# A change to a kernel

A Trainium2 kernel in Tile. Each change is traced through the code before it is run; then its result is given, and at the end why.

## The inputs

From the reference program:

~~~python
D_MODEL = 1024
BATCH = 1
SEQ = 256
DEPTH = 2
CHUNK = 64
Q_BLOCK = 128
HEAD_DIM = 64
N_HEADS_SB = 8
N_HEADS_DIFF = 4
N_HEADS_CHUNK = D_MODEL // HEAD_DIM
D_SB = N_HEADS_SB * HEAD_DIM
D_DIFF = N_HEADS_DIFF * 2 * HEAD_DIM
D_MIX = D_SB + D_DIFF
D_IN_EVEN = 3 * D_SB + 3 * D_DIFF
ROPE_THETA = 500000.0
ROT_DIM = HEAD_DIM // 4
LEFT_CHUNKS = 8
BAND = (LEFT_CHUNKS + 1) * CHUNK
REL_CLIP = 128
N_REL = 2 * REL_CLIP + 1
D_FF_DENSE = 2816
N_EXPERTS = 8
TOP_K = 2
D_FF_EXPERT = 3584
RMS_EPS = 1e-6
N_EVEN = (DEPTH + 1) // 2
N_ODD = DEPTH // 2
kernel_name = 'hybrid_stickbreak_diff_chunkband_moe_trunk'
F32 = jnp.float32
~~~

The reference program's inputs, by name, type and shape:

~~~text
x: float32 [1, 256, 1024]
positions: int32 [1, 256]
ev_attn_norm: float32 [1, 1024]
ev_w_in: float32 [1, 1024, 3072]
ev_q_norm: float32 [1, 64]
ev_k_norm: float32 [1, 64]
ev_lambda_q1: float32 [1, 64]
ev_lambda_k1: float32 [1, 64]
ev_lambda_q2: float32 [1, 64]
ev_lambda_k2: float32 [1, 64]
ev_subln: float32 [1, 128]
ev_w_out: float32 [1, 1024, 1024]
ev_ffn_norm: float32 [1, 1024]
ev_w_gate: float32 [1, 1024, 2816]
ev_w_up: float32 [1, 1024, 2816]
ev_w_down: float32 [1, 2816, 1024]
od_attn_norm: float32 [1, 1024]
od_w_qkv: float32 [1, 1024, 3072]
od_q_norm: float32 [1, 64]
od_k_norm: float32 [1, 64]
od_rel_bias: float32 [1, 16, 257]
od_w_out: float32 [1, 1024, 1024]
od_ffn_norm: float32 [1, 1024]
od_router: float32 [1, 1024, 8]
od_we_gate: float32 [1, 8, 1024, 3584]
od_we_up: float32 [1, 8, 1024, 3584]
od_we_down: float32 [1, 8, 3584, 1024]
~~~

## The kernel

This version passes the check below. Parts that the changes do not touch are left out, as marked.

~~~python
import math
from collections import deque
from contextlib import ExitStack, contextmanager
import concourse.bass as bass
import concourse.tile as tile
from concourse import mybir
from concourse._compat import with_exitstack
F32 = mybir.dt.float32
F32R = mybir.dt.float32r
BF = mybir.dt.bfloat16
I32 = mybir.dt.int32
U32 = mybir.dt.uint32
AF = mybir.ActivationFunctionType
OP = mybir.AluOpType
AX = mybir.AxisListType
EngineType = mybir.EngineType
P = 128
D = 1024
S = 256
T = S // P
KB = D // P
HD = 64
N_DF = 4
FFD = 2816
NE = 8
FFE = 3584
EPS = 1e-6
THETA = 500000.0
ROT = 16
NEG = -1.0e38
LAM_INIT = 0.8 - 0.6 * math.exp(-0.3 * 0)
CAP = 128
REL_W = 384
SCALE = HD ** -0.5
C_GA0, C_GF0, C_GA1, C_GF1, C_HG, C_DG, C_FREQ, C_RG, C_LAM, C_SUB, C_END = 0, 8, 16, 24, 32, 34, 36, 44, 76, 332, 460
RAW_A, RAW_B, SPLIT = 7, 7, 5
@with_exitstack
def kernel_body(ctx: ExitStack, tc: tile.TileContext, A: dict, out: bass.AP):
    nc = tc.nc
    consts = ctx.enter_context(tc.tile_pool(name="consts", bufs=1))
    raws = ctx.enter_context(tc.tile_pool(name="raws", bufs=RAW_A))
    wsp = ctx.enter_context(tc.tile_pool(name="wsp", bufs=SPLIT))
    sm = ctx.enter_context(tc.tile_pool(name="sm", bufs=2))
    wide = ctx.enter_context(tc.tile_pool(name="wide", bufs=1))
    psm = ctx.enter_context(tc.tile_pool(name="psm", bufs=2, space=bass.MemoryType.PSUM))
    def mm(o, lhsT, rhs, start, stop):
        nc.tensor.matmul(o, lhsT, rhs, start=start, stop=stop, skip_group_check=True)
    def act_set(name):
        return tc.keep_in_program_order(nc.scalar.preload_act_table_set(name)).ins
    def bank(tag):
        return psm.tile([P, 512], F32, name=tag)
    z_at = [0]
    def ztile():
        z_at[0] += 1
        return bank("za" if z_at[0] % 2 else "zb")
    ring = deque([(raws, "raw")] * RAW_A)
    def raw_tile():
        pool, tag = ring[0]
        ring.rotate(-1)
        return pool.tile([P, 4, 512], F32, name=tag)
    def load_cols(segs, pieces=1):
        raw = []
        for k in range(0, KB, 4):
            r = raw_tile()
            s = 4 // pieces
            for i in range(0, 4, s):
                o = 0
                for w, c0, n in segs:
                    nc.sync.dma_start(r[:, i:i + s, o:o + n],
                                      w[(k + i) * P:(k + i + s) * P, c0:c0 + n].rearrange("(kb p) c -> p kb c", p=P))
                    o += n
            raw.append(r)
        return raw
    def load_rows(w, r0, nr):
        raw = []
        for k in range(0, nr, 2):
            r = raw_tile()
            nc.sync.dma_start(r.rearrange("p (f h) c -> p f (h c)", h=2),
                              w[r0 + k * P:r0 + (k + 2) * P, :].rearrange("(f p) c -> p f c", p=P))
            raw.append(r)
        return raw
    def load_halves(w, r0):
        raw = []
        for h in range(2):
            r = raw_tile()
            for i in range(0, 4, 2):
                nc.sync.dma_start(r[:, i:i + 2], w[r0 + i * P:r0 + (i + 2) * P, h * 512:(h + 1) * 512]
                                  .rearrange("(f p) c -> p f c", p=P))
            raw.append(r)
        return raw
    class Blocks:
        def __init__(self, raw):
            self.raw = raw
            self.parts = {}
        def ready(self, i, step=2):
            if i not in self.parts:
                r = self.raw[i // 2][:, 2 * (i % 2):2 * (i % 2) + 2]
                hi = wsp.tile([P, 2, 512], F32R, name="whi")
                lo = wsp.tile([P, 2, 512], F32R, name="wlo")
                for b in range(0, 2, step):
                    s = slice(b, b + step)
                    nc.scalar.activation(hi[:, s], r[:, s], AF.Copy)
                    nc.vector.tensor_tensor(lo[:, s], r[:, s], hi[:, s].bitcast(F32), op=OP.subtract)
                self.parts[i] = hi, lo
        def all(self):
            for i in range(2 * len(self.raw)):
                self.ready(i)
            return self
        def __getitem__(self, b):
            self.ready(b // 2)
            hi, lo = self.parts[b // 2]
            return hi[:, b % 2], lo[:, b % 2]
    class Feed:
        def __init__(self, loads):
            self.loads, self.raw, self.parts, self.at = iter(loads), [], [], 0
        def fill(self, n):
            while len(self.parts) <= n:
                if not self.raw:
                    load = next(self.loads, None)
                    if load is None:
                        return
                    self.raw = [r[:, i:i + 2] for r in load() for i in (0, 2)]
                r = self.raw.pop(0)
                hi = wsp.tile([P, 2, 512], F32R, name="whi")
                lo = wsp.tile([P, 2, 512], F32R, name="wlo")
                nc.scalar.activation(hi, r, AF.Copy)
                nc.vector.tensor_tensor(lo, r, hi.bitcast(F32), op=OP.subtract)
                self.parts.append([(hi[:, i], lo[:, i]) for i in range(2)])
        def take(self, ahead=SPLIT - 1):
            self.fill(self.at + ahead)
            self.at += 1
            return self.parts[self.at - 1]
    @contextmanager
    def in_order():
        bb = nc.cur_bb
        before = bb.bb.instructions[-1] if bb.bb.instructions else None
        yield
        assert nc.cur_bb is bb
        traced = bb.bb.instructions
        start = next((k + 1 for k in reversed(range(len(traced))) if traced[k] is before), 0)
        last = {}
        for i in traced[start:]:
            if i.engine in (EngineType.PE, EngineType.Activation, EngineType.DVE):
                if i.engine in last:
                    tc.add_manual_dep(i, last[i.engine], mybir.DependencyInfo(
                        mybir.DependencyClass.NoSync, mybir.DependencyReason.DATA), reason="in order")
                last[i.engine] = i.name
    def mm3(o, xx, wb, start, stop):
        (xh, xl), (wh, wl) = xx, wb
        mm(o, xh, wh, start, False)
        mm(o, xl, wh, False, False)
        mm(o, xh, wl, False, stop)
    w_in, w_out = A["ev_w_in"][0], A["ev_w_out"][0]
    x = consts.tile([P, T, D], F32, name="x")
    cst = consts.tile([P, C_LAM], F32, name="cst")
    posr = consts.tile([P, T], I32, name="posr")
# ... lines 157 to 160 left out
    def load_x(a, b):
        nc.sync.dma_start(x[:, :, a:b], A["x"][:, a:b].rearrange("(t p) c -> p t c", p=P))
    def load_first(a, b):
        nc.sync.dma_start(first[a // 4][:, a % 4:(b - 1) % 4 + 1],
                          w_in[a * P:b * P, 1536:2048].rearrange("(kb p) c -> p kb c", p=P))
# ... lines 166 to 173 left out
    wr16 = consts.tile([P, KB, 2 * NE], F32R, name="wr16")
    ident = consts.tile([P, P], F32, name="ident")
    nc.gpsimd.memset(ident, 1.0)
    nc.gpsimd.affine_select(ident, ident, pattern=[[1, P]], compare_op=OP.is_equal, fill=0.0,
                            base=0, channel_multiplier=-1)
    def rstd_of(ss, n, w, scale=1.0, name="ry"):
        a = sm.tile([P, T * 8], F32, name="ra")[:, :w]
        y = sm.tile([P, T * 8], F32, name=name)[:, :w]
        u = sm.tile([P, T * 8], F32, name="ru")[:, :w]
        nc.vector.tensor_scalar(a, ss, 1.0 / n, EPS, op0=OP.mult, op1=OP.add)
        nc.scalar.activation(u, a, AF.Ln)
        nc.scalar.activation(y, u, AF.Exp, scale=-0.5)
        nc.vector.tensor_tensor(u, y, y, op=OP.mult)
        nc.vector.tensor_tensor(u, u, a, op=OP.mult)
        nc.vector.tensor_scalar(u, u, -0.5 * scale, 1.5 * scale, op0=OP.mult, op1=OP.add)
        nc.vector.tensor_tensor(y, y, u, op=OP.mult)
        return y
    def split_from(hi, lo, src):
        nc.scalar.activation(hi, src, AF.Copy)
        nc.vector.tensor_tensor(lo, src, hi.bitcast(F32), op=OP.subtract)
    class Norm:
        def __init__(self, gcol):
            self.hT = [wide.tile([P, KB, S], F32R, name="hT" + s) for s in "hl"]
            self.ss = sm.tile([P, T, 2], F32, name="xss")
            self.gcol = gcol
# ... lines 199 to 211 left out
        def squares(self, h, pool, tag, bufs=1):
            for t in range(T):
                sq = pool.tile([P, 512], F32, name="xsq", tag=tag, bufs=bufs)
                nc.scalar.activation(sq, x[:, t, h * 512:h * 512 + 512], AF.Square, accum_out=self.ss[:, t, h:h + 1])
        def rstd(self):
            ss = sm.tile([P, T], F32, name="xs")
            nc.vector.tensor_tensor(ss, self.ss[:, :, 0], self.ss[:, :, 1], op=OP.add)
            self.rx = rstd_of(ss, D, T, name="rx")
        def __getitem__(self, i):
            t, kb = i
            return self.hT[0][:, kb, t * P:(t + 1) * P], self.hT[1][:, kb, t * P:(t + 1) * P]
    def trans_split(src, nkb, parts):
        for kb in range(0, nkb, 2):
            pt = bank("tr").rearrange("p (b s) -> p b s", b=2)
            for b in range(2):
                for t in range(T):
                    nc.tensor.transpose(pt[:, b, t * P:(t + 1) * P], src[:, t, (kb + b) * P:(kb + b + 1) * P], ident)
            split_from(parts[0][:, kb:kb + 2], parts[1][:, kb:kb + 2], pt)
    def trans_keep(src, dst, scale):
        for b in range(0, 4, 2):
            pt = bank("tr").rearrange("p (b s) -> p b s", b=2)
            for i in range(2):
                for t in range(T):
                    nc.tensor.transpose(pt[:, i, t * P:(t + 1) * P], src[:, t, (b + i) * P:(b + i + 1) * P], ident)
            nc.scalar.activation(dst[:, b:b + 2, :], pt, AF.Copy, scale=scale)
    LOW, HIGH = range(0, KB // 2), range(KB // 2, KB)
    def products(norm, wb, plan=None, tag="mm"):
        o = [bank(tag) for _ in range(T)]
        for step in plan or [(t, range(KB)) for t in range(T)]:
            if callable(step):
                step()
            else:
                t, kbs = step
                for kb in kbs:
                    mm3(o[t], norm[t, kb], wb[kb], kb == 0, kb == KB - 1)
        return o
    def head_start(norm):
        return [(0, LOW), lambda: norm.turn(HIGH), (1, LOW), (0, HIGH), (1, HIGH)]
    def rows_half(acc, h, aT, wb, fs, start, stop):
        for i, (fa, fw) in enumerate(fs):
            for t in range(T):
                ts = slice(t * P, (t + 1) * P)
                mm3(acc[h][t], (aT[0][:, fa, ts], aT[1][:, fa, ts]), wb[2 * fw + h], start and i == 0,
                    stop and i == len(fs) - 1)
    def residual(acc, h):
        for t in range(T):
            s = slice(h * 512, h * 512 + 512)
            nc.vector.tensor_tensor(x[:, t, s], x[:, t, s], acc[h][t], op=OP.add)
    def last_rows(acc, aT, wb, nf, norm, junk):
        fs = [(f, f) for f in range(nf)]
        rows_half(acc, 0, aT, wb, fs, False, True)
        residual(acc, 0)
        norm = norm()
        rows_half(acc, 1, aT, wb, fs[:nf // 2], False, False)
        norm.turn(LOW)
        rows_half(acc, 1, aT, wb, fs[nf // 2:], False, True)
        norm.squares(0, *junk)
        residual(acc, 1)
        return norm
    def show(n):
        if A.get("stop") == n:
            for t in range(T):
                nc.sync.dma_start(out[t * P:(t + 1) * P, :], x[:, t, :])
        return A.get("stop") == n
    SEG = ((0, P), (P, S))
    def oT_tiles():
        return [wide.tile([P, KB, S], F32R, name="oT" + s) for s in "hl"]
    def four(oT, i):
        return [o[:, 4 * i:4 * i + 4] for o in oT]
    oT = oT_tiles()
    with ExitStack() as ph:
        act = ph.enter_context(tc.tile_pool(name="act0", bufs=1, reuse_waits="tile"))
        norm = Norm(C_GA0)
        def consts_late():
            lv = late[:, 0:256].rearrange("p (a d) -> p a d", d=HD)
            lp = act.tile([P, 2, HD], F32, name="lp")
            ls = act.tile([P, 2], F32, name="ls")
            for i in range(2):
                nc.vector.tensor_tensor(lp[:, i, :], lv[:, 2 * i, :], lv[:, 2 * i + 1, :], op=OP.mult)
            nc.vector.tensor_reduce(ls, lp, axis=AX.X, op=OP.add)
            nc.scalar.activation(ls, ls, AF.Exp)
            nlam = act.tile([P, 1], F32, name="nlam")
            nc.vector.tensor_tensor(nlam, ls[:, 1:2], ls[:, 0:1], op=OP.subtract)
            nc.vector.tensor_scalar(nlam, nlam, -LAM_INIT, None, op0=OP.add)
            subg = act.tile([P, 2 * HD], F32, name="subg")
            nc.vector.tensor_scalar(subg, late[:, C_SUB - C_LAM:C_SUB - C_LAM + 2 * HD], 1.0 - LAM_INIT, None, op0=OP.mult)
            return nlam, subg
        def keep(o, dst):
            for t in range(T):
                nc.vector.tensor_scalar(dst[:, t], o[t], norm.rx[:, t:t + 1], None, op0=OP.mult)
        def head_squares(o):
            ss = sm.tile([P, T, 8], F32, name="hss")
            for t in range(T):
                sq = act.tile([P, 512], F32, name="hsq", tag="sq")
                nc.scalar.activation(sq, o[t], AF.Square, scale=norm.rx[:, t:t + 1])
                nc.vector.tensor_reduce(ss[:, t], sq.rearrange("p (h d) -> p h d", d=HD), axis=AX.X, op=OP.add)
            return ss.rearrange("p t h -> p (t h)")
        dq = act.tile([P, 2, T, 512], F32, name="dq", tag="n8")
        def diff_prep(o, m, r):
# ... lines 311 to 314 left out
            rp = act.tile([P, 4, T, 8, 8], F32, name="rp", tag="e", bufs=2)
# ... lines 316 to 318 left out
            nc.vector.tensor_tensor(rp[:, 3], x1, s1, op=OP.mult)
            nc.vector.tensor_tensor(x1, rp[:, 0], rp[:, 1], op=OP.subtract)
            nc.vector.tensor_tensor(x2, rp[:, 2], rp[:, 3], op=OP.add)
            if m:
                nc.vector.tensor_tensor(d4, d4, r.rearrange("p (t h) -> p t h", t=T)[:, :, :, None]
                                        .to_broadcast([P, T, 8, HD]), op=OP.mult)
        dqT = act.tile([P, 4, S], F32, name="dqT")
        dkT = act.tile([P, 4, S], F32, name="dkT")
        qT = act.tile([P, 4, S], F32, name="qT")
        kT = act.tile([P, 4, S], F32, name="kT")
        def diff_scores(hh):
            zs = [ztile() for _ in range(2)]
            for m in range(2):
                ps = slice(m * HD, m * HD + HD)
                mm(zs[m][:, 0:P], dqT[ps, hh, 0:P], dkT[ps, hh, 0:P], True, False)
            for m in range(2):
                ps = slice(m * HD, m * HD + HD)
                mm(zs[m][:, P:384], dqT[ps, hh, P:S], dkT[ps, hh, :], False, False)
            for m in range(2):
                mm(zs[m][:, 0:384], identb, cmask, False, True)
            mx = sm.tile([P, 2, T], F32, name="mx", bufs=4)
            sums = sm.tile([P, 2, T], F32, name="sums", bufs=4)
            e = act.tile([P, 2, 384], F32, name="e", bufs=2)
            for m in range(2):
                for t, (a, w) in enumerate(SEG):
                    nc.vector.tensor_reduce(mx[:, m, t:t + 1], zs[m][:, a:a + w], axis=AX.X, op=OP.max, negate=True)
                rm = rq[:, :, 2 * hh + m]
                nc.vector.tensor_tensor(mx[:, m], mx[:, m], rm, op=OP.mult)
                for t, (a, w) in enumerate(SEG):
                    nc.scalar.activation(e[:, m, a:a + w], zs[m][:, a:a + w], AF.Exp, bias=mx[:, m, t:t + 1],
                                         scale=rm[:, t:t + 1], accum_out=sums[:, m, t:t + 1])
            nc.vector.reciprocal(sums, sums)
            nc.vector.tensor_scalar(sums[:, 1], sums[:, 1], nlam, None, op0=OP.mult)
            for t, (a, n) in enumerate(SEG):
                nc.vector.tensor_scalar(e[:, 0, a:a + n], e[:, 0, a:a + n], sums[:, 0, t:t + 1], None, op0=OP.mult)
                nc.vector.scalar_tensor_tensor(e[:, 0, a:a + n], e[:, 1, a:a + n], sums[:, 1, t:t + 1], e[:, 0, a:a + n],
                                               op0=OP.mult, op1=OP.add)
            pt = bank("tr")
            for b in range(3):
                nc.tensor.transpose(pt[:, b * P:(b + 1) * P], e[:, 0, b * P:(b + 1) * P], ident)
            wT = act.tile([P, 384], F32, name="dwT", tag="w384", bufs=9)
            nc.scalar.activation(wT, pt[:, :384], AF.Copy)
            return wT
        od = act.tile([P, T, 512], F32, name="od", tag="n4")
        oss = act.tile([P, T, N_DF], F32, name="oss")
        def diff_out(hh, wT):
            ov = bank("tr")
            c = slice(hh * P, hh * P + P)
            mm(ov[:, 0:P], wT[:, 0:P], vd[:, 0, c], True, True)
            mm(ov[:, P:S], wT[:, P:2 * P], vd[:, 0, c], True, False)
            mm(ov[:, P:S], wT[:, 2 * P:384], vd[:, 1, c], False, True)
            nc.vector.tensor_copy(od[:, :, c], ov[:, :S].rearrange("p (t c) -> p t c", t=T))
            for t in range(T):
                osq = act.tile([P, P], F32, name="osq", tag="sq")
                nc.scalar.activation(osq, ov[:, t * P:(t + 1) * P], AF.Square, accum_out=oss[:, t, hh:hh + 1])
        def diff_norm():
            r = rstd_of(oss.rearrange("p t h -> p (t h)"), P, T * N_DF).rearrange("p (t h) -> p t h", t=T)
            for t in range(T):
                for hh in range(N_DF):
                    c = slice(hh * P, hh * P + P)
                    nc.vector.scalar_tensor_tensor(od[:, t, c], od[:, t, c], r[:, t, hh:hh + 1], subg,
                                                   op0=OP.mult, op1=OP.mult)
        def stick_scores(h):
            hp, ps = h // 2, slice((h % 2) * HD, (h % 2) * HD + HD)
            z = ztile()
            mm(z[:, 0:S], kT[ps, hp, 0:P], qT[ps, hp, :], True, False)
            mm(z[:, S:384], kT[ps, hp, P:S], qT[ps, hp, P:S], False, False)
            mm(z[:, 0:384], identb, smask, False, True)
            zv = z[:, 0:384]
            e = act.tile([P, 384], F32, name="se", bufs=2)
            nc.scalar.activation(e, zv, AF.Abs)
            nc.scalar.activation(e, e, AF.Exp, scale=-1.0)
            nc.scalar.activation(e, e, AF.Ln, bias=1.0)
            nc.vector.scalar_tensor_tensor(e, zv, 0.0, e, op0=OP.max, op1=OP.add)
            mm(z[:, 0:384], suf, e, False, False)
            mm(z[:, P:S], negones, e[:, S:384], False, True)
            w = act.tile([P, 384], F32, name="sw", tag="w384", bufs=9)
            nc.scalar.activation(w, zv, AF.Exp)
            return w
        def stick_out(hp, ws):
            ov = bank("tr")
            for kb, (a, b) in enumerate(((0, S), (S, 384))):
                for j in range(2):
                    c = slice((2 * hp + j) * HD, (2 * hp + j + 1) * HD)
                    mm(ov[j * HD:(j + 1) * HD, kb * P:S], vs[:, kb, c], ws[j][:, a:b], kb == 0, kb == 1)
            split_from(oT[0][:, hp], oT[1][:, hp], ov[:, :S])
        with in_order():
            wb = Blocks(first)
            warm = act.tile([P, 512], BF, name="warm", tag="sq")
# ... lines 408 to 417 left out
            o = products(norm, wb, [
                (0, one[0]), (1, one[0]), (0, one[1]), (1, one[1]), lambda: wb.ready(2), (0, pairs[1]),
                lambda: turned.append(norm.turn(HIGH)), lambda: wb.ready(3), (1, pairs[1]), (0, pairs[2]), (1, pairs[2]),
                (0, pairs[3]), (1, pairs[3])])
            norm.squares(0, act, "sq")
            norm.squares(1, act, "sq")
        cmask = act.tile([P, 384], BF, name="cmask")
        nc.vector.memset(cmask, 0.0)
        nc.vector.memset(cmask[0:64, 64:128], NEG)
        nc.vector.memset(cmask[0:64, 320:384], NEG)
        smask = act.tile([P, 384], BF, name="smask")
        nc.gpsimd.memset(smask, 0.0)
        nc.gpsimd.affine_select(smask[:, 0:S], smask[:, 0:S], pattern=[[1, S]], compare_op=OP.is_gt, fill=NEG,
                                base=0, channel_multiplier=-1)
        nc.gpsimd.affine_select(smask[:, S:384], smask[:, S:384], pattern=[[1, P]], compare_op=OP.is_gt,
                                fill=NEG, base=0, channel_multiplier=-1)
        suf = act.tile([P, P], F32, name="suf")
        nc.gpsimd.memset(suf, -1.0)
        nc.gpsimd.affine_select(suf, suf, pattern=[[-1, P]], compare_op=OP.is_ge, fill=0.0, base=0,
                                channel_multiplier=1)
        negones = act.tile([P, P], F32, name="negones")
        nc.gpsimd.memset(negones, -1.0)
        identb = act.tile([P, P], BF, name="identb")
        nc.gpsimd.tensor_copy(identb, ident)
        late = act.tile([P, C_END - C_LAM], F32, name="late")
        nc.sync.dma_start(late, A["small"][:, C_LAM:])
        with tc.issue_after(turned[0]):
            posf = act.tile([P, T], F32, name="posf")
            nc.vector.tensor_copy(posf, posr)
            ang = act.tile([P, T, 8], F32, name="ang")
# ... lines 448 to 452 left out
            for nm, sh in (("cos", 0.25), ("sin", 0.0)):
                kf = act.tile([P, T, 8], F32, name="kf")
                ki = act.tile([P, T, 8], I32, name="ki")
                r = act.tile([P, T, 8], F32, name="rr")
                nc.vector.tensor_scalar(kf, ang, 1.0 / (2.0 * math.pi), sh, op0=OP.mult, op1=OP.add)
                nc.vector.tensor_copy(ki, kf)
                nc.vector.tensor_copy(kf, ki)
                nc.vector.scalar_tensor_tensor(r, kf, -C1, ang, op0=OP.mult, op1=OP.add)
                nc.vector.scalar_tensor_tensor(r, kf, -C2, r, op0=OP.mult, op1=OP.add)
                if sh:
                    nc.vector.tensor_scalar(r, r, 0.5 * math.pi, None, op0=OP.add)
                nc.vector.tensor_scalar(r, r, math.pi, -math.pi, op0=OP.min, op1=OP.max)
                cs[nm] = act.tile([P, T, 8], F32, name=nm)
                tc.keep_in_program_order(nc.scalar.activation(cs[nm], r, AF.Sin))
        logs = act_set("natural_log_exp_and_others")
        rot = act.tile([P, 2, 4, T, 8], F32, name="rot")
# ... lines 469 to 472 left out
        dg = act.tile([P, 2], F32, name="dg")
# ... lines 474 to 484 left out
        qn = act.tile([P, T, 512], F32, name="qn", tag="n4")
# ... lines 486 to 490 left out
        kn = act.tile([P, T, 512], F32, name="kn", tag="n4")
        wTs = [diff_scores(hh) for hh in range(2)]
        o = products(norm, Blocks(load_cols([(w_in, 512, 512)])))
        keep(o, kn)
        trans_keep(kn, kT, 1.0)
        wTs += [diff_scores(hh) for hh in range(2, N_DF)]
        sws = [stick_scores(h) for h in range(2)]
        vv = act.tile([P, 2, T, 512], F32, name="vv", tag="n8")
        vd, vs = vv[:, 0], vv[:, 1]
        o = products(norm, Blocks(load_cols([(w_in, 2560, 512)])))
        keep(o, vd)
        for hh in range(N_DF):
            diff_out(hh, wTs[hh])
        sws += [stick_scores(h) for h in range(2, 5)]
        diff_norm()
        o = products(norm, Blocks(load_cols([(w_in, 1024, 512)])))
        keep(o, vs)
        trans_split(od, 4, four(oT, 1))
        sws += [stick_scores(h) for h in range(5, 8)]
        acc = [[bank("mm") for _ in range(T)], [bank("za") for _ in range(T)]]
        for hp in range(4):
            stick_out(hp, sws[2 * hp:2 * hp + 2])
        wb = Blocks(load_rows(w_out, 512, 4))
        for h in range(2):
            rows_half(acc, h, four(oT, 1), wb, [(f, f) for f in range(4)], True, False)
        norm = last_rows(acc, four(oT, 0), Blocks(load_rows(w_out, 0, 4)), 4, lambda: Norm(C_GF0), (act, "sq"))
    if show(0):
        return
    with ExitStack() as ph:
        act = ph.enter_context(tc.tile_pool(name="act1", bufs=1, reuse_waits="tile"))
        wg, wu, wd = A["ev_w_gate"][0], A["ev_w_up"][0], A["ev_w_down"][0]
        acc = [[bank("za" if h else "zb") for t in range(T)] for h in range(2)]
        chunks = [(0, 256)] + [(c, 512) for c in range(256, FFD, 512)]
        def gate_up(c0, n, plan=None):
            a = act.tile([P, T, 512], F32, name="a", bufs=2)
            if n == 512:
                gb = Blocks(load_cols([(wg, c0, 512)]))
            else:
                gb = Blocks(load_cols([(wg, c0, n), (wu, c0, n)]))
            g = products(norm, gb, plan)
            if plan:
# ... lines 532 to 537 left out
            if n == 512:
                us = products(norm, Blocks(load_cols([(wu, c0, 512)])))
            for t in range(T):
                nc.vector.scalar_tensor_tensor(a[:, t, :n], us[t], norm.rx[:, t:t + 1], a[:, t, :n],
                                               op0=OP.mult, op1=OP.mult)
            aT = [act.tile([P, 4, S], F32R, name="aT" + s, bufs=2) for s in "hl"]
# ... lines 544 to 546 left out
        for c0, n in chunks:
            aT = gate_up(c0, n, None if c0 else head_start(norm))
            if pend:
                p0, pn, pT = pend
                wb = Blocks(load_rows(wd, p0, pn // P))
                for h in range(2):
                    rows_half(acc, h, pT, wb, [(f, f) for f in range(pn // P)], p0 == 0, False)
            pend = (c0, n, aT)
        act_set("natural_log_exp_and_others")
        norm = last_rows(acc, pend[2], Blocks(load_rows(wd, pend[0], 4)), 4, lambda: Norm(C_GA1), (act, "a", 2))
    if show(1):
        return
    w_qkv, w_out = A["od_w_qkv"][0], A["od_w_out"][0]
    oT = oT_tiles()
    with ExitStack() as ph:
        act = ph.enter_context(tc.tile_pool(name="act2", bufs=1, reuse_waits="tile"))
        hg = act.tile([P, 2], F32, name="hg")
        nc.vector.tensor_scalar(hg[:, 0:1], cst[:, C_HG:C_HG + 1], SCALE, None, op0=OP.mult)
        nc.vector.tensor_copy(hg[:, 1:2], cst[:, C_HG + 1:C_HG + 2])
        rel = A["rel"]
        wr = act.tile([P, KB, NE], F32, name="wr")
        nc.scalar.dma_start(wr, A["router"])
        split_from(wr16[:, :, 0:NE], wr16[:, :, NE:], wr)
        def band_scores(pr, qT, kT, rq):
            hp = pr % 4
            rb = act.tile([P, 2, S], F32, name="rb", bufs=2)
            nc.gpsimd.dma_start(rb, bass.AP(tensor=rel.tensor, offset=rel.offset + 2 * pr * REL_W + 1,
                                            ap=[[1, P], [REL_W, 2], [1, S]]))
            nc.gpsimd.memset(rb[0:64, :, 0:64], NEG)
            zs = [ztile() for _ in range(2)]
            for j in range(2):
                ps = slice(j * HD, j * HD + HD)
                mm(zs[j][:, 0:P], qT[ps, hp, 0:P], kT[ps, hp, 0:P], True, False)
            for j in range(2):
                ps = slice(j * HD, j * HD + HD)
                mm(zs[j][:, P:384], qT[ps, hp, P:S], kT[ps, hp, :], False, True)
            e = act.tile([P, 2, 384], F32, name="e", bufs=2)
            mx = sm.tile([P, 2, T], F32, name="mx", bufs=4)
            sums = sm.tile([P, 2, T], F32, name="sums", bufs=4)
            eTs = []
            for j in range(2):
# ... lines 588 to 600 left out
                eT = act.tile([P, 384], F32, name="eT", bufs=8)
# ... lines 602 to 604 left out
        def band_out(pr, eTs, v):
            hp = pr % 4
            ov = bank("tr")
            cs = [slice((2 * hp + j) * HD, (2 * hp + j + 1) * HD) for j in range(2)]
            for j in range(2):
                mm(ov[j * HD:(j + 1) * HD, 0:S], v[:, 0, cs[j]], eTs[j][:, 0:S], True, False)
            for j in range(2):
                mm(ov[j * HD:(j + 1) * HD, P:S], v[:, 1, cs[j]], eTs[j][:, S:384], False, True)
            split_from(oT[0][:, pr], oT[1][:, pr], ov[:, :S])
        QT, KT, RQ, V, E = {}, {}, {}, {}, {}
        def qk(half, plan=None):
            n8 = act.tile([P, 2, T, 512], F32, name="qkn", tag="n8")
            QT[half] = act.tile([P, 4, S], F32, name="qT")
            KT[half] = act.tile([P, 4, S], F32, name="kT")
# ... lines 619 to 631 left out
            def turn():
                trans_keep(n8[:, 1], KT[half], hg[:, 1:2])
            return turn
        def vv(half):
            V[half] = act.tile([P, T, 512], F32, name="v")
            keep(products(norm, Blocks(load_cols([(w_qkv, 2 * D + half * 512, 512)]))), V[half])
        def scores(prs):
            for pr in prs:
                E[pr] = band_scores(pr, QT[pr // 4], KT[pr // 4], RQ[pr // 4])
# ... lines 641 to 656 left out
    def rows_all(acc, aT, wb, nf, start):
        for f in range(nf):
            for h in range(2):
                rows_half(acc, h, aT, wb, [(f, f)], start and f == 0, False)
    rows_all(acc, four(oT, 0), Blocks(load_rows(w_out, 0, 4)), 4, True)
    eg, eu, ed = A["od_we_gate"][0], A["od_we_up"][0], A["od_we_down"][0]
    NC_E = FFE // 512
    LATE, AHEAD, TURN = 2, 5, 1
    def weights_of(e):
        for c in range(NC_E):
            yield lambda: load_cols([(eg[e], c * 512, 512)])
            yield lambda: load_cols([(eu[e], c * 512, 512)])
            if c:
                yield lambda: load_rows(ed[e], (c - 1) * 512, 4)
        if e < NE - 1:
            yield lambda: load_rows(ed[e], (NC_E - 1) * 512, 4)
        else:
            yield lambda: load_halves(ed[e], (NC_E - 1) * 512)
    def weights():
        for e in range(NE):
            yield from weights_of(e)
    with ExitStack() as ph:
        act = ph.enter_context(tc.tile_pool(name="act3", bufs=1, reuse_waits="tile"))
        rawb = ph.enter_context(tc.tile_pool(name="rawb", bufs=RAW_B, reuse_waits="tile"))
        iota8 = act.tile([P, 8], F32, name="iota8")
        nc.gpsimd.iota(iota8, pattern=[[1, 8]], base=0, channel_multiplier=0, allow_small_or_imprecise_dtypes=True)
        iotas = act.tile([P, P], F32, name="iotas")
        nc.gpsimd.iota(iotas, pattern=[[1, P]], base=0, channel_multiplier=0, allow_small_or_imprecise_dtypes=True)
        both = act.tile([P, 2, P], BF, name="both", tag="disp")
        tri, ones = both[:, 0], both[:, 1]
        nc.gpsimd.memset(tri, 1.0)
        nc.gpsimd.affine_select(tri, tri, pattern=[[1, P]], compare_op=OP.is_gt, fill=0.0, base=0,
                                channel_multiplier=-1)
        nc.gpsimd.memset(ones, 1.0)
        comb = act.tile([P, T, NE], F32, name="comb")
        sel = act.tile([P, T, NE], F32, name="sel")
        pos = act.tile([P, T, NE], F32, name="pos")
        most = act.tile([P, 1], I32, name="most")
        yx = act.tile([P, T, D], F32, name="yx")
        def dispatch(e):
            dt = act.tile([P, T, P], F32R, name="disp")
            for t in range(T):
                nc.vector.tensor_scalar(dt[:, t], iotas, pos[:, t, e:e + 1], sel[:, t, e:e + 1],
                                        op0=OP.is_equal, op1=OP.mult)
            return dt.bitcast(F32)
        class Rows:
            def __init__(self, dt):
                self.dt = dt
                self.xg = None
                self.rs = act.tile([P, 1], F32, name="rs", bufs=2)
            def gather(self, kbs):
                self.xg = self.xg or wide.tile([P, 2, KB, P], F32R, name="hTh")
                o = bank("zb").rearrange("p (b s) -> p b s", b=4)
                for b, kb in enumerate(kbs):
                    for t in range(T):
                        mm(o[:, b], x[:, t, kb * P:(kb + 1) * P], self.dt[:, t], t == 0, t == T - 1)
                gains = [cst[:, C_GF1 + kb:C_GF1 + kb + 1] for kb in kbs]
                for b, kb in enumerate(kbs):
                    nc.scalar.activation(self.xg[:, 0, kb], o[:, b], AF.Copy, scale=gains[b])
                for b, kb in enumerate(kbs):
                    nc.vector.scalar_tensor_tensor(self.xg[:, 1, kb], o[:, b], gains[b], self.xg[:, 0, kb].bitcast(F32),
                                                   op0=OP.mult, op1=OP.subtract)
            def rstd(self):
                o = bank("zb")
                for t in range(T):
                    mm(o[:, 0:1], self.dt[:, t], norm.rx[:, t:t + 1], t == 0, t == T - 1)
                nc.vector.tensor_copy(self.rs, o[:, 0:1])
            def products(self, feed, between=None, tag="mm", ahead=2 * SPLIT):
                o = bank(tag)
                for p in range(4):
                    w = feed.take(min(SPLIT - 1, ahead - p))
                    for i in range(2):
                        kb = 2 * p + i
                        mm3(o, (self.xg[:, 0, kb], self.xg[:, 1, kb]), w[i], kb == 0, kb == KB - 1)
                    if between and between[p]:
                        between[p]()
                return o
        class Scatter:
            def __init__(self, e, dt, y, first):
                self.e, self.dt, self.y, self.first = e, dt, y, first
            def turn(self):
                self.dT = act.tile([P, T, P], F32R, name="dT")
                pt = bank("tr")
                for t in range(T):
                    nc.tensor.transpose(pt[:, t * P:(t + 1) * P], self.dt[:, t], ident)
                nc.scalar.activation(self.dT, pt[:, :S].rearrange("p (t s) -> p t s", t=T), AF.Copy)
            def split(self, h):
                split_from(wk[1][:, 0], wk[1][:, 1], self.y[h])
            def add(self, h, store=False):
                s = slice(h * 512, h * 512 + 512)
                for t in range(T):
                    o = bank("zb")
                    mm(o, self.dT[:, t], wk[1][:, 0], True, False)
                    mm(o, self.dT[:, t], wk[1][:, 1], False, True)
                    nc.vector.scalar_tensor_tensor(yx[:, t, s], o, comb[:, t, self.e:self.e + 1],
                                                   (x if self.first else yx)[:, t, s], op0=OP.mult, op1=OP.add)
                    if store:
                        nc.sync.dma_start(out[t * P:(t + 1) * P, s], yx[:, t, s])
        def expert(e, rows, feed, first, before, base):
            y = []
            last = e == NE - 1
            aT = [wk[0].rearrange("p i (f s) -> p i f s", f=4)] * NC_E
            def down(c, p):
                y.extend([bank("za") for h in range(2)] if not y else [])
                w = feed.take(LATE if last and c >= NC_E - 2 else SPLIT - 1)
                for i in range(2):
                    f, h = p, i
                    if last and c == NC_E - 1:
                        f, h = (2 * p + i) % 4, p // 2
                    mm3(y[h], (aT[c][:, 0, f], aT[c][:, 1, f]), w[i], c == 0 and f == 0, c == NC_E - 1 and f == 3)
            def turn(c, a):
                pt = bank("tr").rearrange("p (f s) -> p f s", f=4)
                for f in range(4):
                    nc.tensor.transpose(pt[:, f], a[:, f * P:(f + 1) * P], ident)
                split_from(aT[c][:, 0], aT[c][:, 1], pt)
            s = Scatter(e, rows.dt, y, base == 0 and e == 0)
            nxt = None
            for c in range(NC_E):
                hooks = [None] * 8
                if c == 0 and before:
                    hooks = [lambda: before.split(0), None, lambda: before.add(0), lambda: before.split(1),
                             None, lambda: before.add(1), None, None]
                if c == 2:
# ... lines 780 to 782 left out
                if c or not first:
                    g = rows.products(feed, hooks[:4])
                    a = act.tile([P, 512], F32, name="a")
                    nc.scalar.activation(a, g, AF.Silu, scale=rows.rs)
                u = rows.products(feed, hooks[4:], "za" if first and not c else "mm",
                                  AHEAD if last and c == NC_E - 1 else 2 * SPLIT)
                if not c and first:
                    a = act.tile([P, 512], F32, name="a")
                    nc.scalar.activation(a, first(), AF.Copy)
                nc.vector.scalar_tensor_tensor(a, u, rows.rs, a, op0=OP.mult, op1=OP.mult)
                if c == NC_E - 1:
                    if last:
                        aT[c] = wide.tile([P, 2, 4, P], F32R, name="hTh")
                    else:
                        nxt = Rows(dispatch(e + 1))
                if c:
                    for p in range(4):
                        down(c - 1, p)
                        if p == TURN and aT[c] is not aT[c - 1]:
                            turn(c, a)
                    if aT[c] is aT[c - 1]:
                        turn(c, a)
                if nxt:
                    nxt.gather(range(0, 4))
                    nxt.gather(range(4, 8))
            for p in range(4):
                down(NC_E - 1, p)
                if nxt and p == 2:
                    nxt.rstd()
                if last and p == 1:
                    s.split(0)
            if last:
                s.add(0, True)
                s.split(1)
                s.add(1, True)
            return nxt, s
        def experts(rows, feed, first, base):
            before = None
            for e in range(NE):
                rows, before = expert(e, rows, feed, first if e == 0 else None, before, base)
        def loads():
            yield lambda: load_rows(w_out, 512, 4)
            ring.extend([(rawb, "rawb")] * RAW_B)
            yield from weights()
        feed = Feed(loads())
        wk = []
        with in_order():
            aT = four(oT, 1)
            def out_rows(h, f):
                for t in range(T):
                    ts = slice(t * P, (t + 1) * P)
                    mm3(acc[h][t], (aT[0][:, f, ts], aT[1][:, f, ts]), w2[f][h], False, f == 3)
# ... lines 835 to 840 left out
            out_rows(1, 0)
            feed.fill(5)
            out_rows(1, 1)
            norm.turn(LOW)
            feed.fill(6)
            out_rows(1, 2)
            out_rows(1, 3)
            norm.squares(0, act, "a")
            residual(acc, 1)
            feed.fill(7)
            w = wide.tile([P, 2, 2, 512], F32R, name="oTl")
            wk[:] = [w[:, 0], w[:, 1]]
            pz = psm.tile([2 * NE, S], F32, name="zb")
            def logits(kbs):
                for j in range(2):
                    for kb in kbs:
                        mm(pz, wr16[:, kb], norm.hT[j][:, kb], kb == 0 and j == 0, kb == KB - 1 and j == 1)
            g = [bank("mm") for _ in range(T)]
            wg = []
            def gate(t, p):
                if len(wg) <= p:
                    wg.append(feed.take(0))
                for i in range(2):
                    kb = 2 * p + i
                    mm3(g[t], norm[t, kb], wg[p][i], kb == 0, kb == KB - 1)
# ... lines 866 to 872 left out
            zT = act.tile([P, 512], F32, name="a")[0:2 * NE, 0:S]
# ... lines 874 to 881 left out
            m8 = act.tile([P, T, 8], F32, name="m8")
            i8 = act.tile([P, T, 8], U32, name="i8")
            if8 = act.tile([P, T, 8], F32, name="if8")
# ... lines 885 to 889 left out
            oh = act.tile([P, T, 2, 8], F32, name="oh")
# ... lines 891 to 893 left out
            selb = act.tile([P, T, NE], BF, name="selb")
            nc.vector.tensor_tensor(selb, oh[:, :, 0], oh[:, :, 1], op=OP.add)
            nc.vector.tensor_tensor(sel, oh[:, :, 0], oh[:, :, 1], op=OP.add)
            gt = act.tile([P, T, 4], F32, name="gt")
# ... lines 898 to 910 left out
            mo = act.tile([P, 1], F32, name="mo")
# ... lines 912 to 917 left out
            sh = wide.tile([P, 2, T, 512], F32R, name="oTh")
            def first_silu(t):
                sg = act.tile([P, 512], F32, name="a")
                nc.scalar.activation(sg, g[t], AF.Silu, scale=norm.rx[:, t:t + 1])
                split_from(sh[:, 0, t], sh[:, 1, t], sg)
# ... lines 923 to 937 left out
            def first():
                o = bank("mm")
                for i in range(2):
                    for t in range(T):
                        mm(o, rows.dt[:, t].bitcast(F32R), sh[:, i, t], i == 0 and t == 0, i == 1 and t == T - 1)
                return o
# ... lines 944 to 953 left out
_BIG = ("ev_w_in", "ev_w_out", "ev_w_gate", "ev_w_up", "ev_w_down", "od_w_qkv", "od_w_out",
        "od_we_gate", "od_we_up", "od_we_down")
def kernel(**inputs):
# ... lines 957 to 961 left out
    one = {n: np.asarray(a)[0] for n, a in inputs.items()}
# ... lines 963 to 967 left out
    def every(row):
        return np.broadcast_to(row, (P, row.shape[0]))
    freq = np.power(THETA, -np.arange(0, ROT, 2) / ROT).astype(np.float32)
    arrays["small"] = np.ascontiguousarray(np.concatenate(
        [one[n].reshape(KB, P).T for n in ("ev_attn_norm", "ev_ffn_norm", "od_attn_norm", "od_ffn_norm")]
        + [np.tile(one[n], 2)[:, None] for n in ("od_q_norm", "od_k_norm")]
        + [np.tile(np.concatenate([np.ones(ROT, np.float32), one[n][ROT:]]), 2)[:, None]
# ... lines 975 to 979 left out
    for n, a in arrays.items():
        args[n] = nc.dram_tensor("in_" + n, a.shape, mybir.dt.from_np(a.dtype), kind="ExternalInput").ap()
    out = nc.dram_tensor("out_0", (S, D), F32, kind="ExternalOutput").ap()
# ... lines 983 to 987 left out
~~~

## The check

Each version is built for the chip and then run in the instruction-level simulator with its race detector on. The run must end, and the outputs must be finite and agree with the reference within bounds. A version can fail by a data race, a semaphore race, a deadlock, NaN or inf, wrong values, a read of memory that it has not written, or a refusal by the build. The simulator fills memory that was never written with NaN and refuses most reads of bytes that still belong to an earlier tile. Tile gives a tile its slot at its first write; tiles of one tag take their slots in the order in which the code first writes them, while other ready work may be reordered; a deadlock over slots is found when the kernel is built.

## Change 1, to the kernel above

~~~diff
--- before.py
+++ after.py
@@ -71,20 +71,23 @@
                     o += n
             raw.append(r)
         return raw
-    def load_rows(w, r0, nr):
+    def load_rows(w, r0, nr, pieces=1):
         raw = []
         for k in range(0, nr, 2):
             r = raw_tile()
-            nc.sync.dma_start(r.rearrange("p (f h) c -> p f (h c)", h=2),
-                              w[r0 + k * P:r0 + (k + 2) * P, :].rearrange("(f p) c -> p f c", p=P))
+            s = 2 // pieces
+            for i in range(0, 2, s):
+                nc.sync.dma_start(r[:, 2 * i:2 * i + 2 * s].rearrange("p (f h) c -> p f (h c)", h=2),
+                                  w[r0 + (k + i) * P:r0 + (k + i + s) * P, :].rearrange("(f p) c -> p f c", p=P))
             raw.append(r)
         return raw
     def load_halves(w, r0):
         raw = []
         for h in range(2):
             r = raw_tile()
-            for i in range(0, 4, 2):
-                nc.sync.dma_start(r[:, i:i + 2], w[r0 + i * P:r0 + (i + 2) * P, h * 512:(h + 1) * 512]
+            s = 2 - h
+            for i in range(0, 4, s):
+                nc.sync.dma_start(r[:, i:i + s], w[r0 + i * P:r0 + (i + s) * P, h * 512:(h + 1) * 512]
                                   .rearrange("(f p) c -> p f c", p=P))
             raw.append(r)
         return raw
@@ -116,15 +119,15 @@
         def fill(self, n):
             while len(self.parts) <= n:
                 if not self.raw:
-                    load = next(self.loads, None)
+                    load, step = next(self.loads, (None, 0))
                     if load is None:
                         return
-                    self.raw = [r[:, i:i + 2] for r in load() for i in (0, 2)]
-                r = self.raw.pop(0)
+                    self.raw = [(r[:, i:i + 2], step) for r in load() for i in (0, 2)]
+                r, step = self.raw.pop(0)
                 hi = wsp.tile([P, 2, 512], F32R, name="whi")
                 lo = wsp.tile([P, 2, 512], F32R, name="wlo")
-                nc.scalar.activation(hi, r, AF.Copy)
-                nc.vector.tensor_tensor(lo, r, hi.bitcast(F32), op=OP.subtract)
+                for i in range(0, 2, step):
+                    split_from(hi[:, i:i + step], lo[:, i:i + step], r[:, i:i + step])
                 self.parts.append([(hi[:, i], lo[:, i]) for i in range(2)])
         def take(self, ahead=SPLIT - 1):
             self.fill(self.at + ahead)
@@ -335,7 +338,8 @@
                 ps = slice(m * HD, m * HD + HD)
                 mm(zs[m][:, P:384], dqT[ps, hh, P:S], dkT[ps, hh, :], False, False)
             for m in range(2):
-                mm(zs[m][:, 0:384], identb, cmask, False, True)
+                for c in (64, 320):
+                    mm(zs[m][:, c:c + 64], identb[0:64], cmask, False, c == 320)
             mx = sm.tile([P, 2, T], F32, name="mx", bufs=4)
             sums = sm.tile([P, 2, T], F32, name="sums", bufs=4)
             e = act.tile([P, 2, 384], F32, name="e", bufs=2)
@@ -383,7 +387,8 @@
             z = ztile()
             mm(z[:, 0:S], kT[ps, hp, 0:P], qT[ps, hp, :], True, False)
             mm(z[:, S:384], kT[ps, hp, P:S], qT[ps, hp, P:S], False, False)
-            mm(z[:, 0:384], identb, smask, False, True)
+            for c in (0, S):
+                mm(z[:, c:c + P], identb, smask, False, c == S)
             zv = z[:, 0:384]
             e = act.tile([P, 384], F32, name="se", bufs=2)
             nc.scalar.activation(e, zv, AF.Abs)
@@ -421,16 +426,12 @@
                 (0, pairs[3]), (1, pairs[3])])
             norm.squares(0, act, "sq")
             norm.squares(1, act, "sq")
-        cmask = act.tile([P, 384], BF, name="cmask")
-        nc.vector.memset(cmask, 0.0)
-        nc.vector.memset(cmask[0:64, 64:128], NEG)
-        nc.vector.memset(cmask[0:64, 320:384], NEG)
-        smask = act.tile([P, 384], BF, name="smask")
+        cmask = act.tile([64, 64], BF, name="cmask")
+        nc.vector.memset(cmask, NEG)
+        smask = act.tile([P, P], BF, name="smask")
         nc.gpsimd.memset(smask, 0.0)
-        nc.gpsimd.affine_select(smask[:, 0:S], smask[:, 0:S], pattern=[[1, S]], compare_op=OP.is_gt, fill=NEG,
-                                base=0, channel_multiplier=-1)
-        nc.gpsimd.affine_select(smask[:, S:384], smask[:, S:384], pattern=[[1, P]], compare_op=OP.is_gt,
-                                fill=NEG, base=0, channel_multiplier=-1)
+        nc.gpsimd.affine_select(smask, smask, pattern=[[1, P]], compare_op=OP.is_gt, fill=NEG, base=0,
+                                channel_multiplier=-1)
         suf = act.tile([P, P], F32, name="suf")
         nc.gpsimd.memset(suf, -1.0)
         nc.gpsimd.affine_select(suf, suf, pattern=[[-1, P]], compare_op=OP.is_ge, fill=0.0, base=0,
@@ -664,14 +665,15 @@
     LATE, AHEAD, TURN = 2, 5, 1
     def weights_of(e):
         for c in range(NC_E):
-            yield lambda: load_cols([(eg[e], c * 512, 512)])
-            yield lambda: load_cols([(eu[e], c * 512, 512)])
+            pieces = 2 if e == NE - 1 and c == NC_E - 1 else 1
+            yield lambda: load_cols([(eg[e], c * 512, 512)], pieces), 2
+            yield lambda: load_cols([(eu[e], c * 512, 512)], pieces), 2
             if c:
-                yield lambda: load_rows(ed[e], (c - 1) * 512, 4)
+                yield lambda: load_rows(ed[e], (c - 1) * 512, 4, pieces), 2
         if e < NE - 1:
-            yield lambda: load_rows(ed[e], (NC_E - 1) * 512, 4)
+            yield lambda: load_rows(ed[e], (NC_E - 1) * 512, 4), 2
         else:
-            yield lambda: load_halves(ed[e], (NC_E - 1) * 512)
+            yield lambda: load_halves(ed[e], (NC_E - 1) * 512), 1
     def weights():
         for e in range(NE):
             yield from weights_of(e)
@@ -740,14 +742,16 @@
                 for t in range(T):
                     nc.tensor.transpose(pt[:, t * P:(t + 1) * P], self.dt[:, t], ident)
                 nc.scalar.activation(self.dT, pt[:, :S].rearrange("p (t s) -> p t s", t=T), AF.Copy)
-            def split(self, h):
-                split_from(wk[1][:, 0], wk[1][:, 1], self.y[h])
-            def add(self, h, store=False):
+            def split(self, h, to=1):
+                self.yy = wk[to]
+                split_from(self.yy[:, 0], self.yy[:, 1], self.y[h])
+            def add(self, h, store=False, yy=None):
+                yy = yy if yy is not None else self.yy
                 s = slice(h * 512, h * 512 + 512)
                 for t in range(T):
                     o = bank("zb")
-                    mm(o, self.dT[:, t], wk[1][:, 0], True, False)
-                    mm(o, self.dT[:, t], wk[1][:, 1], False, True)
+                    mm(o, self.dT[:, t], yy[:, 0], True, False)
+                    mm(o, self.dT[:, t], yy[:, 1], False, True)
                     nc.vector.scalar_tensor_tensor(yx[:, t, s], o, comb[:, t, self.e:self.e + 1],
                                                    (x if self.first else yx)[:, t, s], op0=OP.mult, op1=OP.add)
                     if store:
@@ -812,8 +816,9 @@
                 if last and p == 1:
                     s.split(0)
             if last:
-                s.add(0, True)
-                s.split(1)
+                y0 = s.yy
+                s.split(1, 0)
+                s.add(0, True, y0)
                 s.add(1, True)
             return nxt, s
         def experts(rows, feed, first, base):
@@ -821,7 +826,7 @@
             for e in range(NE):
                 rows, before = expert(e, rows, feed, first if e == 0 else None, before, base)
         def loads():
-            yield lambda: load_rows(w_out, 512, 4)
+            yield lambda: load_rows(w_out, 512, 4), 2
             ring.extend([(rawb, "rawb")] * RAW_B)
             yield from weights()
         feed = Feed(loads())
~~~

### Trace

1. The hunks in order.
- `load_rows` gains `pieces`; each `raw`/`rawb` tile is filled by one or two DMAs.
- `load_halves`: step `s = 2 - h`, so 2 DMAs for h=0 and 4 for h=1.
- `Feed.fill`: loads become `(load, step)` pairs; `whi`/`wlo` are split in pieces of `step`.
- `diff_scores`: the mask matmul becomes two 64-column matmuls with `identb[0:64]`, into `za`/`zb` banks.
- `stick_scores`: the mask matmul becomes two 128-column matmuls at c=0 and c=256.
- `cmask` shrinks to [64,64], all NEG; `smask` shrinks to [128,128].
- `weights_of`: `pieces` of 2 for e=7, c=6; the yields are rewritten with `, 2` or `, 1`.
- `Scatter.split`/`add`: the target is `wk[to]`, kept as `self.yy`.
- End of `expert`: half 1 of the last expert is split into `wk[0]`.
- `loads`: the `w_out` yield gains `, 2`.

2. `load_rows`. With pieces=1: s=2, i=0, destination `r[:, 0:4]` as [128,2,1024], source rows `r0+k*P` to `r0+(k+2)*P`, also [128,2,1024]. With pieces=2: s=1; i=0 writes `r[:, 0:2]` from block k, i=1 writes `r[:, 2:4]` from block k+1, each [128,1,1024]. For k=0 and k=2, four row blocks land at index `2*f+h`. All four slices of each tile are written once.

3. `load_halves`. h=0: i=0,2, blocks 0:2 and 2:4. h=1: i=0,1,2,3, one block each, columns 512:1024. Both tiles are covered whole, and source and destination shapes match at [128,s,512].

4. `diff_scores`. Is the mask the same? The old `cmask` held NEG at rows 0:64, columns 64:128 and 320:384. The new matmul has lhsT `identb[0:64]` of [64,128] and rhs [64,64]; the output is [128,64], matching `zs[m][:, c:c + 64]`. Output rows 0:64 take NEG, rows 64:128 take 0 × NEG, a zero. Both operands are bf16 in SBUF and start at partition 0. Do they accumulate? `mm(zs[m][:, 0:P], ..., True, False)` clears the bank's bits and sets columns 0:128; `mm(zs[m][:, P:384], ..., False, False)` overwrites and sets 128:384. Columns 64:128 and 320:384 are therefore set, and the mask adds. A new matter is the row tile: for m=1 the score matmul uses `ps` = 64:128 and the mask matmul, now on rows 0:64, writes the same bank `zs[1]`, with only the two m=0 mask matmuls between them on TensorE. The Trainium skill, "PSUM — Partial Sum Buffer", says that two TensorE writes from different row tiles into one bank and quadrant raise a collision when they overlap. The old mask used all 128 rows. No printed line puts a wait between `mm(zs[1][:, P:384], ...)` and `mm(zs[1][:, 64:128], identb[0:64], ...)`, so a bank conflict is possible here if the program gets to run.

5. `stick_scores`. The old `smask[:, 0:S]` kept 0 where `j - p > 0`; for j of 128 or more and p up to 127 this always holds, so columns 128:256 were zero. Columns 0:128 and 256:384 held the same triangle, which the new [128,128] `smask` reproduces. The bits of 0:256 and 256:384 are set by the two score matmuls, so both masks add. `identb` spans 128 rows, so no half row tile is added. `memset` and `affine_select` write `smask` before the first `stick_scores` is traced. The values are unchanged.

6. `Scatter`. For e below 7 the hooks call `before.split(0)`, `before.add(0)`, `before.split(1)`, `before.add(1)`: `to=1`, `self.yy = wk[1]`, as before. For e=7: `s.split(0)` at p=1 fills `wk[1]`; `y0 = s.yy` keeps it; `s.split(1, 0)` writes `wk[0]`; `s.add(0, True, y0)` reads `wk[1]`; `s.add(1, True)` reads `wk[0]`. Is `wk[0]` still needed? `aT[0..5]` alias it, while `aT[6]` is the separate `hTh` tile for the last expert. The last reads of `wk[0]` are `down(5, p)`, traced earlier, and `wk[0]` is a slice of the tile `w`, whose write-after-read Tile tracks. `y[1]` ends at p=3, before the split is traced. This hunk holds.

7. `Feed.fill`, the split. step=2 gives one `split_from` over [128,2,512]; step=1 gives i=0,1, each [128,1,512]. `split_from` is defined later in the body but before `Feed` is used. Both halves of `hi` and `lo` are written either way.

8. The yields. `fill` does `load, step = next(self.loads, (None, 0))`, so each item must unpack into two. The first item comes from `yield lambda: load_rows(w_out, 512, 4), 2`. How does Python parse it? A lambda body is a single expression, and an unparenthesised comma ends it. `yield` takes an expression list, so the item is the tuple `(lambda: load_rows(...), 2)`. The unpacking succeeds, with load a function and step 2. The same holds for every yield in `weights_of`, with step 1 for `load_halves`. At exhaustion `(None, 0)` unpacks and `if load is None: return` leaves.

9. Late binding of `pieces` and `c`. Each lambda is called at `for r in load()` directly after `next`, while the generator is suspended at that yield. For e=0, c=0 pieces is 1; for e=3, c=4 it is 1; for e=7, c=6 it is 2, for gate, up and `load_rows(ed[7], 2560, 4, 2)`. `load_cols` with pieces=2 has s=2, i=0,2, covering `r[:, 0:2]` and `r[:, 2:4]`. The order and count of `raw_tile()`, `whi` and `wlo` allocations is unchanged: two raw tiles and four parts per load. Slot pressure is the same, and SBUF use falls with the smaller masks. Lines 835 to 840, 866 to 872 and 944 to 953, which also use `feed`, are left out.

10. Back to step 4 with the queue order on TensorE for one head: A0 (rows 0:64, `zs[0]`), A1 (rows 64:128, `zs[1]`), B0 (rows 0:64, `zs[0]`), B1 (rows 64:128, `zs[1]`, 256 columns), then M0a, M0b (rows 0:64, `zs[0]`), M1a, M1b (rows 0:64, `zs[1]`). `zs[0]` sees only the row tile at 0. `zs[1]` sees the tile at 64 and then the tile at 0, both 64 rows high, on all four quadrants; M1a at 64:128 and M1b at 320:384, the latter adding onto columns B1 writes. The Trainium skill, "TensorE: Matmul & The Clock Gate", says matmuls in different row groups run concurrently, starting and ending in program order. M0a and M0b stream 64 columns each, 128 together, against the 256 of B1, so B1 can be writing `zs[1]` when M1a starts. Tile gives two TensorE instructions queue order only, which does not cover different row tiles in one bank. The removed 128-row mask matmul spanned both row groups. All operands of M1a are ready early, so no data wait separates it from B1.

11. Weighing. The DMA, feed, stick mask and scatter hunks close on their lines. One fault stands: in `diff_scores`, first at hh=0, m=1, `mm(zs[m][:, c:c + 64], identb[0:64], cmask, False, c == 320)` writes the bank that the row tile at 64 wrote, with no wait between them. The arithmetic in order would be right, so wrong values rank below it. A refusal at build is possible but no printed line shows one. The forecast is a PSUM bank conflict reported as a data race.

Verdict before the run: it fails with a data race (chance of passing: 33 in 100).

### Result

The version failed with a data race.

~~~text
PsumBankConflict: PSUM bank conflict (core 0): PE WRITE(zb_552) and the earlier PE WRITE(zb_552) both use PSUM bank 6, partitions 0-31, and nothing orders them: the earlier instruction is PE instruction #209 and engine PE is only synchronized with PE instructions through #195. PSUM collision: two Tensor Engine matmuls from different row tiles (stationary operands at SBUF partitions 64 and 0, tiling mode 64x128) write the same PSUM bank quadrant (partitions 0-127 and 0-127) without ordering. The PE array runs different row tiles of one tiling mode concurrently; on trn2 this is NRT error 1004 (PSUM_COLLISION) at 4 or more fp32 columns per matmul and silently wrong sums at 1-2 columns.
Prior Instruction I-556 :  PE Matmult out=[dt.float32@zb_552_set+128:[[512, 128], [1, 256]]] in=[dt.float32@dkT_103_set+65536:[[1024, 64], [1, 256]], dt.float32@dqT_102_set+65664:[[1024, 64], [1, 128]]] start_tensor_calc=False stop_tensor_calc=False tile_size=(64, 128) tile_position=(64, 0) 
Current Instruction I-559 :  PE Matmult out=[dt.float32@zb_552_set+64:[[512, 128], [1, 64]]] in=[dt.bfloat16@cmask_238_set:[[64, 64], [1, 64]], dt.bfloat16@identb_250_set:[[128, 64], [1, 128]]] start_tensor_calc=False stop_tensor_calc=False tile_size=(64, 128) tile_position=(0, 0) ldweights=False 
~~~

## Trying a fix

Steps 4 and 10 found this: I-556 is B1 (`dkT`, `dqT`, row tile 64), I-559 is M1a (`identb[0:64]`, `cmask`, row tile 0), both in `zb_552`. The repair must give the mask matmuls all 128 rows again, keeping 64 columns; `stick_scores` already uses 128 rows.

~~~diff
--- before.py
+++ after.py
@@ -340,5 +340,5 @@
             for m in range(2):
                 for c in (64, 320):
-                    mm(zs[m][:, c:c + 64], identb[0:64], cmask, False, c == 320)
+                    mm(zs[m][:, c:c + 64], identb, cmask, False, c == 320)
             mx = sm.tile([P, 2, T], F32, name="mx", bufs=4)
             sums = sm.tile([P, 2, T], F32, name="sums", bufs=4)
@@ -427,6 +427,7 @@
             norm.squares(0, act, "sq")
             norm.squares(1, act, "sq")
-        cmask = act.tile([64, 64], BF, name="cmask")
-        nc.vector.memset(cmask, NEG)
+        cmask = act.tile([P, 64], BF, name="cmask")
+        nc.vector.memset(cmask, 0.0)
+        nc.vector.memset(cmask[0:64], NEG)
         smask = act.tile([P, P], BF, name="smask")
         nc.gpsimd.memset(smask, 0.0)
~~~

The mask matmul spans both row groups, as in the passing kernel, so it is no longer a 64-row tile beside B1. Rows 0:64 of both column ranges still receive NEG and rows 64:128 receive zero. `cmask` keeps 128 bytes per partition, so the space total stands. The remaining risk is a second fault hidden behind this early stop, in the feed pieces or the last scatter; the trace closed both, so it weighs little. Chance of passing: 88 in 100.

The patched version passed the check.

It was not run on a chip. The patch cures the fault and gives up only the 64-row height of the mask operands. "Must give the mask matmuls all 128 rows" is too strong: m=0 never mixed row tiles, and for m=1 operands at rows 64:128 that select output rows 0:64 would also do. The feed, DMA and scatter hunks passed with it, untested alone.

## Why change 1 failed

The rule comes from the message and from the Trainium skill, "PSUM — Partial Sum Buffer", which agree: different row tiles of one tiling mode may not write one bank and quadrant together, even at disjoint columns. Before the change, the write that followed the m=1 score matmul in its bank used all 128 rows of `identb`.

On a chip an overlap at 64 columns raises error 1004 by both sources (not run).

The trace in hindsight. The forecast was right. Step 4 raised the pair and step 10 decided it. The result settles two doubts: the conflict that step 4 called "possible" is reported, and the build accepted the `identb[0:64]` operand and the [64, 64] `cmask`, which step 11 left open. Step 9 says that three left-out ranges of lines use `feed`; they are not printed, so neither that nor how they use it can be read here. The patched version keeps the `pieces`, `step` and `wk[to]` edits and passed, so no fault of theirs showed there. The trace named no second fault, and none appeared.

To carry over. When a change gives a matmul operands of fewer than 128 partitions, or moves their start partition, list the other matmuls that write the same PSUM bank and quadrant and compare their operands' start partitions. Different row tiles of one tiling mode, such as the 64-row tiles at 0 and 64 here, conflict when they write one bank and quadrant with only queue order between them, even on disjoint columns.
